# Rebalancing of the trunk kernel's block boundaries: second weight split on GpSimd, joined sums of squares, shifted residual adds, later table loads

A Trainium2 kernel in raw Bass, reviewed for correctness before it was run.

## The reference

~~~python
import math
import jax
import jax.numpy as jnp
from jax import lax
import numpy as np
D_MODEL = 1024
BATCH = 1
SEQ = 512
DEPTH = 2
HEAD_DIM = 64
A_HEADS = 8
A_WIDTH = A_HEADS * HEAD_DIM
DILATED_PATTERNS = ((128, 1), (512, 4), (2048, 16))
DIL_BLOCK = 128
DIFF_HEADS = 4
DIFF_QK_WIDTH = 2 * DIFF_HEADS * HEAD_DIM
DIFF_V_DIM = 2 * HEAD_DIM
DIFF_V_WIDTH = DIFF_HEADS * DIFF_V_DIM
Q_BLOCK = 128
ATT_IN_WIDTH = 3 * A_WIDTH + 2 * DIFF_QK_WIDTH + DIFF_V_WIDTH
ATT_MIX_WIDTH = A_WIDTH + DIFF_V_WIDTH
ROPE_THETA = 10000.0
HGRN_EXPAND = 128
HGRN_HEADS = D_MODEL // HGRN_EXPAND
HGRN_KEY_DIM = HGRN_EXPAND
HGRN_VAL_DIM = D_MODEL // HGRN_HEADS
HGRN_FORGET_WIDTH = HGRN_HEADS * HGRN_KEY_DIM
HGRN_VAL_WIDTH = HGRN_HEADS * HGRN_VAL_DIM
REC_IN_WIDTH = 2 * HGRN_FORGET_WIDTH + 2 * HGRN_VAL_WIDTH
REC_MIX_WIDTH = HGRN_VAL_WIDTH
HGRN_CHUNK = 64
FFN_HIDDEN = (8 * D_MODEL + 3 * 256 - 1) // (3 * 256) * 256
N_ATT_LAYERS = (DEPTH + 1) // 2
N_REC_LAYERS = DEPTH // 2
NORM_EPS = 1e-6
NEG_INF = -1e30
kernel_name = 'hybrid_dilated_diff_hgrn2_trunk'
def rms_norm(x, gain):
    xf = x.astype(jnp.float32)
    y = xf * lax.rsqrt(jnp.mean(xf * xf, axis=-1, keepdims=True) + NORM_EPS)
    return (y * gain.astype(jnp.float32)).astype(x.dtype)
def rope_tables(seq_len, dim):
    inv_freq = ROPE_THETA ** (-jnp.arange(0, dim, 2, dtype=jnp.float32) / dim)
    ang = jnp.arange(seq_len, dtype=jnp.float32)[:, None] * inv_freq[None, :]
    return jnp.cos(ang), jnp.sin(ang)
def apply_rope(x, cos, sin):
    xf = x.astype(jnp.float32)
    x1, x2 = jnp.split(xf, 2, axis=-1)
    out = jnp.concatenate([x1 * cos - x2 * sin, x2 * cos + x1 * sin], axis=-1)
    return out.astype(x.dtype)
def split_heads(t, n_heads, head_dim):
    b, s, _ = t.shape
    return t.reshape(b, s, n_heads, head_dim).transpose(0, 2, 1, 3)
def merge_heads(t):
    b, h, s, d = t.shape
    return t.transpose(0, 2, 1, 3).reshape(b, s, h * d)
def dilated_window_attention(q, k, v, window, dilation):
    b, h, s, d = q.shape
    span = window // dilation
    L = s // dilation
    nb = -(-L // DIL_BLOCK)
    Lp = nb * DIL_BLOCK
    def to_blocks(t):
        t = t.reshape(b, h, L, dilation, d).transpose(0, 1, 3, 2, 4)
        t = jnp.pad(t, ((0, 0), (0, 0), (0, 0), (0, Lp - L), (0, 0)))
        return t.reshape(b, h, dilation, nb, DIL_BLOCK, d)
    qb, kb, vb = to_blocks(q), to_blocks(k), to_blocks(v)
    def with_prev(t):
        prev = jnp.pad(t, ((0, 0), (0, 0), (0, 0), (1, 0), (0, 0), (0, 0)))[:, :, :, :-1]
        return jnp.concatenate([prev, t], axis=4)
    kc, vc = with_prev(kb), with_prev(vb)
    scores = jnp.einsum('bhrnqd,bhrnkd->bhrnqk', qb, kc).astype(jnp.float32) * (d ** -0.5)
    qi = jnp.arange(DIL_BLOCK)[:, None]
    ki = jnp.arange(2 * DIL_BLOCK)[None, :] - DIL_BLOCK
    rel = qi - ki
    key_idx = jnp.arange(nb)[:, None, None] * DIL_BLOCK + ki[None]
    mask = (rel >= 0) & (rel <= span) & (key_idx >= 0)
    scores = jnp.where(mask, scores, NEG_INF)
    lse = jax.nn.logsumexp(scores, axis=-1)
    probs = jnp.exp(scores - lse[..., None])
    out = jnp.einsum('bhrnqk,bhrnkd->bhrnqd', probs, vc.astype(jnp.float32))
    def from_blocks(t):
        t = t.reshape(b, h, dilation, Lp, t.shape[-1])[:, :, :, :L]
        return t.transpose(0, 1, 3, 2, 4).reshape(b, h, s, t.shape[-1])
    return from_blocks(out), from_blocks(lse[..., None])[..., 0]
def longnet_attention(q, k, v):
    outs, lses = [], []
    for window, dilation in DILATED_PATTERNS:
        o, l = dilated_window_attention(q, k, v, window, dilation)
        outs.append(o)
        lses.append(l)
    weights = jax.nn.softmax(jnp.stack(lses), axis=0)
    return jnp.einsum('pbhs,pbhsd->bhsd', weights, jnp.stack(outs)).astype(q.dtype)
def differential_attention(q, k, v, lam):
    b, h2, s, d = q.shape
    h = h2 // 2
    nb = s // Q_BLOCK
    q_blocks = q.reshape(b, h2, nb, Q_BLOCK, d).transpose(2, 0, 1, 3, 4)
    key_pos = jnp.arange(s)
    vf = v.astype(jnp.float32)
    def one_block(args):
        q_blk, blk_idx = args
        sc = jnp.einsum('bhqd,bhkd->bhqk', q_blk, k).astype(jnp.float32) * (d ** -0.5)
        q_pos = blk_idx * Q_BLOCK + jnp.arange(Q_BLOCK)
        sc = jnp.where(key_pos[None, :] <= q_pos[:, None], sc, NEG_INF)
        p = jax.nn.softmax(sc, axis=-1).reshape(b, h, 2, Q_BLOCK, s)
        w = p[:, :, 0] - lam * p[:, :, 1]
        return jnp.einsum('bhqk,bhkd->bhqd', w, vf)
    out = lax.map(one_block, (q_blocks, jnp.arange(nb)))
    return out.transpose(1, 2, 0, 3, 4).reshape(b, h, s, v.shape[-1])
def attention_mixer(h, w_in, lambda_params, subln_gain, w_out, lambda_init, cos, sin):
    proj = h @ w_in
    cuts = [A_WIDTH, 2 * A_WIDTH, 3 * A_WIDTH, 3 * A_WIDTH + DIFF_QK_WIDTH,
            3 * A_WIDTH + 2 * DIFF_QK_WIDTH]
    qa, ka, va, qd, kd, vd = jnp.split(proj, cuts, axis=-1)
    qa = apply_rope(split_heads(qa, A_HEADS, HEAD_DIM), cos, sin)
    ka = apply_rope(split_heads(ka, A_HEADS, HEAD_DIM), cos, sin)
    oa = longnet_attention(qa, ka, split_heads(va, A_HEADS, HEAD_DIM))
    qd = apply_rope(split_heads(qd, 2 * DIFF_HEADS, HEAD_DIM), cos, sin)
    kd = apply_rope(split_heads(kd, 2 * DIFF_HEADS, HEAD_DIM), cos, sin)
    lp = lambda_params.astype(jnp.float32)
    lam = jnp.exp(jnp.sum(lp[0] * lp[1])) - jnp.exp(jnp.sum(lp[2] * lp[3])) + lambda_init
    od = differential_attention(qd, kd, split_heads(vd, DIFF_HEADS, DIFF_V_DIM), lam)
    od = rms_norm(od, subln_gain) * (1.0 - lambda_init)
    mixed = jnp.concatenate([merge_heads(oa), merge_heads(od).astype(h.dtype)], axis=-1)
    return mixed @ w_out
def hgrn2_chunkwise(q, k, v, log_f):
    b, h, s, kd = q.shape
    vd = v.shape[-1]
    n = s // HGRN_CHUNK
    def chunks(t):
        return t.reshape(b, h, n, HGRN_CHUNK, t.shape[-1]).transpose(2, 0, 1, 3, 4)
    causal = jnp.tril(jnp.ones((HGRN_CHUNK, HGRN_CHUNK), dtype=bool))[:, :, None]
    def step(state, inp):
        qc, kc, vc, gc = inp
        bcum = jnp.cumsum(gc, axis=2)
        inter = jnp.einsum('bhtk,bhkv->bhtv', qc * jnp.exp(bcum), state)
        diff = bcum[:, :, :, None, :] - bcum[:, :, None, :, :]
        decay = jnp.where(causal, jnp.exp(jnp.where(causal, diff, 0.0)), 0.0)
        attn = jnp.einsum('bhtk,bhsk,bhtsk->bhts', qc, kc, decay)
        intra = jnp.einsum('bhts,bhsv->bhtv', attn, vc)
        b_last = bcum[:, :, -1]
        state = jnp.exp(b_last)[..., None] * state + jnp.einsum(
            'bhsk,bhsv->bhkv', kc * jnp.exp(b_last[:, :, None, :] - bcum), vc)
        return state, inter + intra
    state0 = jnp.zeros((b, h, kd, vd), jnp.float32)
    _, out = lax.scan(step, state0, (chunks(q), chunks(k), chunks(v), chunks(log_f)))
    return out.transpose(1, 2, 0, 3, 4).reshape(b, h, s, vd)
def hgrn2_mixer(h, w_in, lower_bound, g_gain, w_out):
    b, s, _ = h.shape
    proj = h @ w_in
    q, f, i, g = jnp.split(proj, [HGRN_FORGET_WIDTH, 2 * HGRN_FORGET_WIDTH,
                                  2 * HGRN_FORGET_WIDTH + HGRN_VAL_WIDTH], axis=-1)
    forget = lower_bound + (1.0 - lower_bound) * jax.nn.sigmoid(f.astype(jnp.float32))
    log_f = jnp.log(forget)
    k = 1.0 - forget
    qf = jax.nn.silu(q.astype(jnp.float32)) * (HGRN_KEY_DIM ** -0.5)
    o = hgrn2_chunkwise(split_heads(qf, HGRN_HEADS, HGRN_KEY_DIM),
                        split_heads(k, HGRN_HEADS, HGRN_KEY_DIM),
                        split_heads(i.astype(jnp.float32), HGRN_HEADS, HGRN_VAL_DIM),
                        split_heads(log_f, HGRN_HEADS, HGRN_KEY_DIM))
    o = o.transpose(0, 2, 1, 3)
    gate = jax.nn.silu(g.astype(jnp.float32)).reshape(b, s, HGRN_HEADS, HGRN_VAL_DIM)
    o = rms_norm(o, g_gain) * gate
    return o.reshape(b, s, REC_MIX_WIDTH).astype(h.dtype) @ w_out
def swiglu_ffn(h, w_in, w_out):
    gate, up = jnp.split(h @ w_in, 2, axis=-1)
    return (jax.nn.silu(gate) * up) @ w_out
def setup_inputs(seed: int = 0) -> dict:
    key = jax.random.key(seed)
    ks = jax.random.split(key, 12)
    def dense(k, shape, fan_in):
        return jax.random.normal(k, shape, jnp.float32) * fan_in ** -0.5
    x = jax.random.normal(ks[0], (BATCH, SEQ, D_MODEL), jnp.float32)
    norm_gains = 1.0 + 0.05 * jax.random.normal(ks[1], (DEPTH, 4, D_MODEL), jnp.float32)
    att_w_in = dense(ks[2], (N_ATT_LAYERS, D_MODEL, ATT_IN_WIDTH), D_MODEL)
    att_lambda = 0.1 * jax.random.normal(ks[3], (N_ATT_LAYERS, 4, HEAD_DIM), jnp.float32)
    att_subln = 1.0 + 0.05 * jax.random.normal(ks[4], (N_ATT_LAYERS, DIFF_V_DIM), jnp.float32)
    att_w_out = dense(ks[5], (N_ATT_LAYERS, ATT_MIX_WIDTH, D_MODEL), ATT_MIX_WIDTH)
    rec_w_in = dense(ks[6], (N_REC_LAYERS, D_MODEL, REC_IN_WIDTH), D_MODEL)
    rec_lower_bounds = 0.5 * jax.random.normal(ks[7], (N_REC_LAYERS, HGRN_FORGET_WIDTH), jnp.float32)
    rec_gnorm = 1.0 + 0.05 * jax.random.normal(ks[8], (N_REC_LAYERS, HGRN_VAL_DIM), jnp.float32)
    rec_w_out = dense(ks[9], (N_REC_LAYERS, REC_MIX_WIDTH, D_MODEL), REC_MIX_WIDTH)
    ffn_w_in = dense(ks[10], (DEPTH, D_MODEL, 2 * FFN_HIDDEN), D_MODEL)
    ffn_w_out = dense(ks[11], (DEPTH, FFN_HIDDEN, D_MODEL), FFN_HIDDEN)
    return {'x': x, 'norm_gains': norm_gains, 'att_w_in': att_w_in, 'att_lambda': att_lambda,
            'att_subln': att_subln, 'att_w_out': att_w_out, 'rec_w_in': rec_w_in,
            'rec_lower_bounds': rec_lower_bounds, 'rec_gnorm': rec_gnorm, 'rec_w_out': rec_w_out,
            'ffn_w_in': ffn_w_in, 'ffn_w_out': ffn_w_out}
def reference(x, norm_gains, att_w_in, att_lambda, att_subln, att_w_out, rec_w_in,
              rec_lower_bounds, rec_gnorm, rec_w_out, ffn_w_in, ffn_w_out):
    cos, sin = rope_tables(x.shape[1], HEAD_DIM)
    lb_p = jax.nn.softmax(rec_lower_bounds.astype(jnp.float32), axis=0)
    lower_bounds = jnp.cumsum(lb_p, axis=0) - lb_p[0]
    for layer in range(DEPTH):
        gains = norm_gains[layer]
        j = layer // 2
        h = rms_norm(x, gains[0])
        if layer % 2 == 0:
            lambda_init = 0.8 - 0.6 * math.exp(-0.3 * layer)
            m = attention_mixer(h, att_w_in[j], att_lambda[j], att_subln[j], att_w_out[j],
                                lambda_init, cos, sin)
        else:
            m = hgrn2_mixer(h, rec_w_in[j], lower_bounds[j], rec_gnorm[j], rec_w_out[j])
        x = x + rms_norm(m, gains[1])
        h = rms_norm(x, gains[2])
        x = x + rms_norm(swiglu_ffn(h, ffn_w_in[layer], ffn_w_out[layer]), gains[3])
    return x
_drawn_inputs = setup_inputs
def setup_inputs(seed=0):
    import zlib
    import numpy as np
    out = dict(_drawn_inputs(seed))
    spreads = {}
    factors = {'att_lambda': 6.858}
    for name, (base, spread) in spreads.items():
        noise = np.random.default_rng([zlib.crc32(name.encode()), seed]).standard_normal(out[name].shape)
        drawn = base * np.exp(spread * noise) if base else spread * noise
        out[name] = jnp.asarray(drawn.astype(out[name].dtype))
    for name, factor in factors.items():
        out[name] = (out[name] * factor).astype(out[name].dtype)
    return out
~~~

## The kernel before

This version passed the check below.

Parts that the change does not touch are left out, as marked.

~~~python
from contextlib import ExitStack
import numpy as np
import concourse.bass as bass
from concourse import mybir
P = 128
F32 = mybir.dt.float32
F32R = mybir.dt.float32r
U8 = mybir.dt.uint8
ALU = mybir.AluOpType
ACT = mybir.ActivationFunctionType
AXX = mybir.AxisListType.X
D = 1024
T = 512
KT = D // P
TT = T // P
HD = 64
SCALE = HD ** -0.5
FFN = 2816
FT = FFN // P
UC = 256
EPS = 1e-6
LAMBDA_INIT = 0.8 - 0.6 * float(np.exp(-0.3 * 0.0))
BIG = 1e30
CH = 128
LEVELS = (64, 32, 16, 8, 4, 2, 1)
NL = len(LEVELS)
EXP_LN = "natural_log_exp_and_others"
ATT_IN = 0
ATT_OUT = ATT_IN + 12
FFN_IN = (ATT_OUT + 4, ATT_OUT + 4 + 22 + 12 + 16 + 4)
FFN_OUT = (FFN_IN[0] + 22, FFN_IN[1] + 22)
REC_IN = FFN_OUT[0] + 12
REC_OUT = REC_IN + 16
UNITS = FFN_OUT[1] + 12
C_GAIN, C_SUB, C_GN, C_LB, C_ALL = 0, 64, 65, 66, 74
class Steps:
    def __init__(self, sem, names):
        self.sem, self.names, self.k = sem, names, 0
        self.at = {n: k + 1 for k, n in enumerate(names)}
        assert len(self.at) == len(names)
    def wait(self, eng, name, i=0):
        eng.wait_ge(self.sem, i * len(self.names) + self.at[name])
    def done(self, ins, name):
        assert self.names[self.k % len(self.names)] == name, (name, self.names[self.k % len(self.names)])
        self.k += 1
        ins.then_inc(self.sem, 1)
def trunk(nc, x, norm_gains, att_w_in, att_lambda, att_subln, att_w_out, rec_w_in,
          rec_lower_bounds, rec_gnorm, rec_w_out, ffn_w_in, ffn_w_out,
          cos_t, sin_t, mask_a, mask_b, ident_in, level_masks, out):
    with ExitStack() as ctx:
        def sb(name, shape, dt=F32):
            return ctx.enter_context(nc.sbuf_tensor(name, shape, dt))
        def sem(name):
            return ctx.enter_context(nc.semaphore(name))
        def phase(*items):
            with ExitStack() as e:
                return [e.enter_context(nc.sbuf_tensor(n, s, d)) for n, s, d in items]
        bank = [ctx.enter_context(nc.psum_tensor(f"bank{i}", [P, T], F32)) for i in range(8)]
# ... lines 59 to 61 left out
        mix_ffn = sb("mix_ffn", [P, KT, T])
        raw = sb("raw", [P, 2, 8, UC])
        whi = sb("whi", [P, 2, 8, UC], F32R)
        wlo = sb("wlo", [P, 2, 8, UC], F32R)
        ident = sb("ident", [P, P])
        ones = sb("ones", [P, P])
        eps_col = sb("eps_col", [P, 1])
        one_col = sb("one_col", [P, 1])
# ... lines 70 to 78 left out
        (msq,) = (sb("msq", [P, T]),)
        (rope, vtok, qk_st, mskA, mskB, cosr, sinr, rtmp, prob, probT, rsum, nmax, rinv, oss,
         lam_s) = phase(
             ("rope", [P, 4, 2, 2, T], F32), ("vtok", [P, TT, D], F32),
             ("qk_st", [P, 2, 2, T], F32), ("mskA", [P, T], F32), ("mskB", [P, T], F32),
             ("cosr", [P, T], F32), ("sinr", [P, T], F32), ("rtmp", [P, 4, T], F32),
             ("prob", [P, 8, T], F32), ("probT", [P, 2, T], F32),
             ("rsum", [P, 4, 4], F32), ("nmax", [P, 4, 4], F32), ("rinv", [P, 4, 4], F32),
             ("oss", [P, 3, TT], F32), ("lam_s", [P, 8], F32))
        x_in, _skip, lam_in, colsrc = phase(
            ("x_in", [P, TT, D], F32), ("_skip", [P, TT, D], F32), ("lam_in", [P, 4, HD], F32),
            ("colsrc", [P, P], F32))
        _skip, sqs = phase(("_first", [P, KT, T], F32), ("sqs", [P, KT, T], F32))
        by_block = lambda ap: ap.rearrange("p (i d) -> p i d", i=TT)
        oA = [by_block(ap) for ap in (sq_ring[:, 0, :], sq_ring[:, 1, :], xsq[:, :], msq[:, :])]
# ... lines 94 to 118 left out
        rmask_ready = sem("rmask_ready")
        ident_in_sem, small_in, rope_in, masks_in, rmask_in = (
            sem("ident_in"), sem("small_in"), sem("rope_in"), sem("masks_in"), sem("rmask_in"))
        setup = sem("setup")
        colsT, colsR = sem("colsT"), sem("colsR")
# ... lines 124 to 127 left out
        x_sq = sem("x_sq")
        x_sumA, x_sumB = sem("x_sumA"), sem("x_sumB")
        x_odd = sem("x_odd")
        stat_mm, stat_ln, r_ready = sem("stat_mm"), sem("stat_ln"), sem("r_ready")
# ... lines 132 to 156 left out
        def weight_rows(w, k0, nk, col):
            return w.rearrange("(k p) n -> p k n", p=P)[:, k0:k0 + nk, bass.ds(col, UC)]
        def load(sp, pair, slot, src):
            if not (isinstance(pair, int) and pair == 0):
                sp.wait_ge(w_lo, pair * 2 + (slot - 1))
            nk = src.shape[1]
            sp.dma_start(raw[:, slot, 0:nk, :], src).then_inc(raw_in[slot], 16)
        def of_unit(w, slot, halves, part):
            if not halves:
                v = w[:, slot, :, :]
                return v if part is None else v[:, 4 * part:4 * part + 4, :]
            v = w[:, slot, :, :].rearrange("p k n -> p (k n)")
            if w is raw:
                v = v.rearrange("p (kh a x) -> p a kh x", a=2, x=HD // 2)
            else:
                v = v.rearrange("p (a kh x) -> p a kh x", a=2, x=HD // 2)
            n = v.shape[2] // 2
            return v if part is None else v[:, :, n * part:n * part + n, :]
        def split_hi(act, pair, slot, halves=False, part=None):
            if isinstance(pair, int) and pair * 2 + slot >= UNITS:
                return
            if not (isinstance(pair, int) and pair == 0):
                act.wait_ge(unit_done, pair * 2 + (slot - 1))
            act.wait_ge(raw_in[slot], pair * 16 + 16)
            a = nc.scalar.activation(of_unit(whi, slot, halves, part), of_unit(raw, slot, halves, part), ACT.Copy)
            if part != 0:
                a.then_inc(w_hi, 1)
        def split_lo(dve, pair, slot, halves=False, part=None):
            if isinstance(pair, int) and pair * 2 + slot >= UNITS:
                return
            dve.wait_ge(w_hi, pair * 2 + slot + 1)
            v = nc.vector.tensor_tensor(of_unit(wlo, slot, halves, part), of_unit(raw, slot, halves, part),
                                        fview(of_unit(whi, slot, halves, part)), ALU.subtract)
            if part != 0:
                v.then_inc(w_lo, 1)
        def unit_features(pe, pair, slot, nk, hi, lo, banks, k0=0, first=True, last=True,
                          rope_cols=False, ready=None, free=None, w0=0, part=False):
            pe.wait_ge(w_lo, pair * 2 + slot + 1)
            if free is not None:
                pe.wait_ge(*free)
            for k in range(nk):
                if ready is not None:
                    pe.wait_ge(ready[0], ready[1] + k0 + k + 1)
                for m in range(2):
                    if rope_cols:
                        pick = lambda w: w[:, slot].rearrange("p k n -> p (k n)")[:, (m * KT + w0 + k) * P:(m * KT + w0 + k + 1) * P]
                    else:
                        pick = lambda w: w[:, slot, w0 + k, m * P:(m + 1) * P]
                    o = bank[banks + m][:, :]
                    nc.tensor.matmul(o, pick(whi), hi[:, k0 + k, :], start=first and k == 0, stop=False)
                    nc.tensor.matmul(o, pick(whi), lo[:, k0 + k, :], start=False, stop=False)
                    mm = nc.tensor.matmul(o, pick(wlo), hi[:, k0 + k, :], start=False,
                                          stop=last and k == nk - 1)
            if not part:
                mm.then_inc(unit_done, 1)
        def unit_tokens(pe, pair, slot, banks, ready=None, free=None, ks=range(KT)):
            pe.wait_ge(w_lo, pair * 2 + slot + 1)
            if free is not None:
                pe.wait_ge(*free)
            for k in ks:
                if ready is not None:
                    pe.wait_ge(ready[0], ready[1] + k + 1)
                for t in range(TT):
                    o = bank[banks + t // 2][:, (t % 2) * UC:(t % 2 + 1) * UC]
                    a_hi, a_lo = (a[:, k, t * P:(t + 1) * P] for a in (act_hi, act_lo))
                    nc.tensor.matmul(o, a_hi, whi[:, slot, k, :], start=k == 0 and t % 2 == 0,
                                     stop=False, skip_group_check=True)
                    nc.tensor.matmul(o, a_lo, whi[:, slot, k, :], start=False, stop=False,
                                     skip_group_check=True)
                    mm = nc.tensor.matmul(o, a_hi, wlo[:, slot, k, :], start=False,
                                          stop=k == KT - 1, skip_group_check=True)
            if ks[-1] == KT - 1:
                mm.then_inc(unit_done, 1)
        def gain(row, c):
            return cols[:, C_GAIN + row * KT + c:C_GAIN + row * KT + c + 1]
        def tile_act(act, b, c):
            act.wait_ge(x_new, KT * b + c + 1)
            nc.scalar.activation(act_hi[:, c, :], xres[:, c, :], ACT.Copy, scale=gain(2 * b, c)).then_inc(x_hi, 1)
            nc.scalar.activation(sqs[:, c, :], xres[:, c, :], ACT.Square).then_inc(x_sq, 1)
        def tile_lo(dve, b, c):
            dve.wait_ge(x_hi, KT * b + c + 1)
            nc.vector.scalar_tensor_tensor(out=act_lo[:, c, :], in0=xres[:, c, :], scalar=gain(2 * b, c),
                                           in1=fview(act_hi[:, c, :]), op0=ALU.mult,
                                           op1=ALU.subtract).then_inc(x_lo, 1)
        def squares_sum(eng, engine, b, first, done):
            for c in range(first + 1, first + 4):
                eng.wait_ge(x_sq, KT * b + c + 1)
                if c > first + 1:
                    eng.wait_ge(done, 3 * b + c - first - 1)
                engine.tensor_tensor(sqs[:, first, :], sqs[:, first, :], sqs[:, c, :], ALU.add).then_inc(done, 1)
        def stat_pe(pe, b):
            pe.wait_ge(x_sumA, 3 * (b + 1))
            pe.wait_ge(x_sumB, 3 * (b + 1))
            for c in (0, 4):
                nc.tensor.matmul(bank[4][:, :], ones[:, :], sqs[:, c, :], start=c == 0, stop=c == 4)
            for t in range(TT):
                for c in (0, 4):
                    mm = nc.tensor.matmul(bank[5][:, t:t + 1], sqs[:, c, t * P:(t + 1) * P], ones[:, 0:1],
                                          start=c == 0, stop=c == 4)
            mm.then_inc(stat_mm, 1)
        def stat_act(act, b):
            act.wait_ge(stat_mm, b + 1)
            nc.scalar.activation(ln_tmp[:, :], bank[4][:, :], ACT.Ln, scale=1.0 / D, bias=eps_col[:, :])
            nc.scalar.activation(lnT_tmp[:, :], bank[5][:, 0:TT], ACT.Ln, scale=1.0 / D,
                                 bias=eps_col[:, :]).then_inc(stat_ln, 1)
            act.wait_ge(stat_ln, b + 1)
            nc.scalar.activation(rB[:, :], ln_tmp[:, :], ACT.Exp, scale=-0.5)
            nc.scalar.activation(rT[:, :], lnT_tmp[:, :], ACT.Exp, scale=-0.5).then_inc(r_ready, 1)
        def mixer_evac_act(act, b, mix, unit, tile, banks):
            act.wait_ge(unit_done, unit + 1)
            for m in range(2):
                if not (isinstance(tile, int) and tile == 0):
                    act.wait_ge(m_acc, tile + (9 * (b - 1) + m))
                nc.scalar.activation(sq_ring[:, m, :], bank[banks + m][:, :], ACT.Square).then_inc(m_evac, 1)
            for m in range(2):
                nc.scalar.activation(mix[:, bass.ds(tile + m, 1), :].rearrange("p a t -> p (a t)"),
                                     bank[banks + m][:, :], ACT.Copy).then_inc(m_copy, 1)
        def mixer_zero_dve(dve, b):
            if b > 1:
                dve.wait_ge(m_mm, b - 1)
            nc.vector.memset(msq[:, :], 0.0).then_inc(m_acc, 1)
        def mixer_sum_dve(dve, b, tile):
            for m in range(2):
                dve.wait_ge(m_evac, tile + (KT * (b - 1) + m + 1))
                dve.wait_ge(m_acc, tile + (9 * (b - 1) + m + 1))
                nc.vector.tensor_tensor(msq[:, :], msq[:, :], sq_ring[:, m, :], ALU.add).then_inc(m_acc, 1)
        def sum_bank(b):
            return bank[6 if b == 1 else 4][:, :]
        def post_pe(pe, b):
            pe.wait_ge(m_acc, 9 * b)
            nc.tensor.matmul(sum_bank(b), ones[:, :], msq[:, :], start=True, stop=True).then_inc(m_mm, 1)
        NEXT = {1: FFN_IN[0], 2: REC_IN, 3: FFN_IN[1]}
        def post_act(act, b):
            if b < 4:
                split_hi(act, NEXT[b] // 2, 1)
            act.wait_ge(m_mm, b)
            nc.scalar.activation(ln_tmp[:, :], sum_bank(b), ACT.Ln, scale=1.0 / D,
                                 bias=eps_col[:, :]).then_inc(m_ln, 1)
            act.wait_ge(m_ln, b)
            nc.scalar.activation(rM[:, :], ln_tmp[:, :], ACT.Exp, scale=-0.5).then_inc(rM_ready, 1)
            if b < 4:
                for c in range(KT):
                    tile_act(act, b, c)
        def post_add(eng, engine, b, mix, c, done):
            eng.wait_ge(m_scaled, KT * (b - 1) + c + 1)
            engine.tensor_tensor(xres[:, c, :], xres[:, c, :], mix[:, c, :], ALU.add).then_inc(done, 1)
        def post_dve(dve, b, mix):
            if b < 4:
                split_lo(dve, NEXT[b] // 2, 1)
            dve.wait_ge(rM_ready, b)
            dve.wait_ge(m_copy, KT * b)
            for c in range(KT + 2):
                if c < KT:
                    nc.vector.scalar_tensor_tensor(out=mix[:, c, :], in0=mix[:, c, :], scalar=gain(2 * b - 1, c),
                                                   in1=rM[:, :], op0=ALU.mult, op1=ALU.mult).then_inc(m_scaled, 1)
                    if c == 0 or b == 4 and c % 2 == 0:
                        post_add(dve, nc.vector, b, mix, c, x_new)
                if c >= 2 and b < 4:
                    tile_lo(dve, b, c - 2)
            if b < 4:
                squares_sum(dve, nc.vector, b, 0, x_sumA)
        def post_pool(pool, b, mix):
            for c in range(1, KT, 2 if b == 4 else 1):
                post_add(pool, nc.gpsimd, b, mix, c, x_odd if b == 4 else x_new)
            if b < 4:
                squares_sum(pool, nc.gpsimd, b, 4, x_sumB)
        block = ctx.enter_context(nc.Block())
        @block.sync
        def _(sp):
            for t in range(TT):
                sp.dma_start(x_in[:, t, :], x[0, t * P:(t + 1) * P, :]).then_inc(x_in_sem[t], 16)
            w = att_w_in[0]
            def stage(h, slot, into):
                r, q = h % 4, h % 2
                for half in range(2):
                    d = HD * q + 32 * half
                    sp.dma_start(qk_st[d:d + 32, slot, :, :],
                                 rope[32 * r:32 * r + 32, h // 4, :, half, :]).then_inc(into, 16)
            def att_load(u):
                if u < 12:
                    col = (0, 512, 256, 768, 1024, 1280, 1536, 2048, 2560, 1792, 2304, 2816)[u]
                    load(sp, u // 2, u % 2, weight_rows(w, 0, KT, col))
                else:
                    load(sp, u // 2, u % 2, weight_rows(att_w_out[0], 0, KT, (u - ATT_OUT) * UC))
# ... lines 341 to 417 left out
        H_STEPS_T = ["diag0", "diag1"] + [f"lev{l}_{a}" for l in range(4) for a in range(2)] + ["keT0", "keT1"] \
            + [f"lev{l}_{a}" for l in range(4, NL) for a in range(2)] + ["u0", "u1", "o0", "o1"]
        H_STEPS_S = ["diag0", "diag1"] + [f"lev{l}_{a}" for l in range(NL) for a in range(2)]
        EV = ["forget", "key", "scan", "dke", "qgate", "d0", "d1", "mq0", "d2", "mq1", "d3",
              "mq2", "mq3", "d4", "d5", "mq4", "d6", "mq5", "mq6"]
        EA = ["fe", "fl", "fs", "qe", "ql", "g", "qs", "eb", "ebl", "eke"] \
# ... lines 424 to 433 left out
        FV = ["g0", "g1", "u0", "h0", "u1", "h1", "lo0", "lo1"]
        FA = ["s0", "s1", "hi0", "hi1"]
        fvs = [Steps(v, FV) for v in ffn_v]
        fas = [Steps(v, FA) for v in ffn_a]
        A_ITEMS, ITEMS = 32, 48
# ... lines 439 to 448 left out
        UNIT_K = ((0, 1), (2, 3), (4,), (5, 6), (7,), ())
# ... lines 450 to 453 left out
        ROPE_UNITS = {0: (0, 0), 1: (0, 1), 2: (1, 0), 3: (1, 1), 6: (2, 0), 7: (2, 1), 9: (3, 0), 10: (3, 1)}
        ROPE_AT = {u: n for n, u in enumerate(ROPE_UNITS)}
        V_UNITS = (4, 5, 8, 11)
        HI_AT = {0: 7, 5: 8, 11: 9, 17: 10, 23: 11, 33: 12, 40: 13}
# ... lines 458 to 462 left out
        OUT_AT = {39: 0, 40: 1, 41: 2, 42: 3, 43: 4, 45: 5}
        OUT_BANK = (6, 7, 6, 7, 3, 3, 3, 3)
        def copied(eng, m):
            if m >= A_ITEMS:
                eng.wait_ge(pT_act, 24 + m - A_ITEMS + 1)
            elif m % 4 == 3:
                eng.wait_ge(pT_dve, m // 4 + 1)
            else:
                eng.wait_ge(pT_act, 3 * (m // 4) + m % 4 + 1)
        @block.tensor
        def _(pe):
            mm = nc.tensor.matmul
            tr = nc.tensor.transpose
            pe.wait_ge(ident_in_sem, 16)
            pe.wait_ge(small_in, 16 * 5)
# ... lines 478 to 487 left out
            pe.wait_ge(lam_v, 3)
            mm(bank[6][:, 0:1], ones[0:1, :], lam_s[0:1, 4:5], start=True, stop=True).then_inc(lam_t, 1)
            for u in range(4):
                unit_features(pe, u // 2, u % 2, KT, act_hi, act_lo, 2 * (u % 2), rope_cols=True,
                              ready=(x_lo, 0) if u == 0 else None,
                              free=(x_new, 8) if u < 2 else (qk_evac, u - 1))
                if u == 0:
                    stat_pe(pe, 0)
            def scores(n):
# ... lines 497 to 501 left out
                else:
                    slot = (head + 1) % 2
                    if i == 0 and sub == 0:
                        pe.wait_ge(qd_in[slot], 64 * (head // 2 + 1))
                if n >= 3:
                    pe.wait_ge(neg_done, n - 2)
                h = slice(HD * sub, HD * sub + HD)
                mm(bank[n % 3][:, 0:(i + 1) * P], qk_st[h, slot, 0, i * P:(i + 1) * P],
                   qk_st[h, slot, 1, 0:(i + 1) * P], start=True, stop=True).then_inc(sc_done, 1)
            def transposes(m):
                if m < A_ITEMS:
# ... lines 513 to 524 left out
            def values(m):
# ... lines 526 to 540 left out
                for k in range(i + 1):
                    last = mm(bank[4 + h % 2][:, i * width:(i + 1) * width], probT[:, m % 2, k * P:(k + 1) * P],
                              vtok[:, k, col:col + width], start=k == 0, stop=k == i)
                last.then_inc(pv_done, 1)
# ... lines 545 to 559 left out
            def output_part(u, k):
                unit_features(pe, ATT_OUT // 2, u, 1, act_hi, act_lo, (6, 0)[u], ready=(oa_lo, 0), k0=k, w0=k,
                              first=k == 0, last=k == 7, part=k < 7, free=((oa_lo, 4), (neg_done, 64))[u] if k == 0 else None)
            for u in (4, 5):
                unit_tokens(pe, u // 2, u % 2, 4 + 2 * (u % 2), free=((r_ready, 1), (lam_v, 4))[u - 4])
# ... lines 565 to 569 left out
            for m in range(ITEMS):
                unit, ks = unit_of_step(m)
                half = 0
                def projections(ks):
                    for k in ks:
# ... lines 575 to 578 left out
                        if unit in ROPE_AT:
                            unit_features(pe, unit // 2, unit % 2, 1, act_hi, act_lo, 6, k0=k, w0=k, first=k == 0,
                                          last=k == KT - 1, rope_cols=True, free=free, part=k < KT - 1)
                        else:
                            unit_tokens(pe, unit // 2, unit % 2, 6, free=free, ks=(k,))
# ... lines 584 to 606 left out
            def out_projection(base, ready, b):
                for u in range(2 if base == ATT_OUT else 0, 4):
                    unit_features(pe, base // 2 + u // 2, u % 2, KT, act_hi, act_lo,
                                  2 * (u % 2) + (2 if base == ATT_OUT else 0),
                                  ready=ready if u == 0 else None,
                                  free=(m_copy, KT * (b - 1) + 2 * (u - 1)) if u >= 2 and base != ATT_OUT else None)
                post_pe(pe, b)
            def ffn(layer):
                b = 1 + 2 * layer
                fv = fvs[layer]
                def pair(i):
                    peeled = isinstance(i, int)
                    for s in range(2):
                        unit_features(pe, i + FFN_IN[layer] // 2, s, KT, act_hi, act_lo, 2 * s,
                                      ready=(x_lo, KT * b) if peeled and s == 0 else None,
                                      free=None if peeled else (fv.sem, i * len(fv.names) - (len(fv.names) - fv.at["g1" if s == 0 else "u1"])))
                        if peeled and s == 0:
                            stat_pe(pe, b)
                pair(0)
                with pe.Fori(1, FFN // UC) as i:
                    pair(i)
                with pe.Fori(0, 2) as i:
                    for v in range(6):
# ... lines 630 to 638 left out
                        unit_features(pe, i * 3 + (FFN_OUT[layer] // 2 + v // 2), v % 2, nk, hid_hi, hid_lo,
                                      2 * m, k0=8 * kc, first=kc == 0, last=kc == 2)
                post_pe(pe, b + 1)
            out_projection(ATT_OUT, (oa_lo, 0), 1)
# ... lines 643 to 653 left out
            def heads(j):
                ev.wait(pe, "qgate", j)
                for a in range(2):
                    for c in range(TT):
                        cs = slice(c * P, (c + 1) * P)
                        last = mm(bank[6 + a][:, cs], k_sb[:, a, cs], q_sb[:, a, cs], start=True, stop=True)
                    ht.done(last, f"diag{a}")
                for l in range(NL):
# ... lines 662 to 667 left out
                    for a in range(2):
# ... lines 669 to 672 left out
                        for c in range(TT):
                            m = m_sb[:, l % 4, a, c * P:(c + 1) * P]
                            last = mm(bank[6 + a][:, c * P:(c + 1) * P], m, m, start=True, stop=True)
                        ht.done(last, f"lev{l}_{a}")
                for a in range(2):
                    hk.wait(pe, f"keT{a}", j)
                    for c in range(3):
                        last = mm(bank[4 + a][:, c * P:(c + 1) * P], keT[:, a, c, :],
                                  rv[:, c, bass.ds(j * UC + a * P, P)], start=True, stop=True)
                    ht.done(last, f"u{a}")
                for a in range(2):
# ... lines 684 to 686 left out
                    for c in range(TT):
                        cs = slice(c * P, (c + 1) * P)
                        last = mm(bank[6 + a][:, cs], att[:, a, cs], rv[:, c, bass.ds(j * UC + a * P, P)],
                                  start=True, stop=c == 0)
                        if c:
                            last = mm(bank[6 + a][:, cs], qb_sb[:, a, cs], state[:, a, c - 1, :],
                                      start=False, stop=True)
                    ht.done(last, f"o{a}")
                hk.wait(pe, "ocopy1", j)
# ... lines 696 to 714 left out
            for u in range(4):
                gated_transposes(u)
            out_projection(REC_OUT, (gT_lo, 0), 3)
            ffn(1)
            for c in range(KT):
                if c % 2:
                    pe.wait_ge(x_odd, c // 2 + 1)
                else:
                    pe.wait_ge(x_new, 4 * KT + c // 2 + 1)
                b = (0, 1, 2, 3, 5, 6, 7, 4)[c]
                for t in range(TT):
                    last = tr(bank[b][:, t * P:(t + 1) * P], xres[:, c, t * P:(t + 1) * P], ident[:, :])
                last.then_inc(yT_done, 1)
        @block.gpsimd
        def _(pool):
            g = nc.gpsimd
            g.memset(ones[:, :], 1.0)
            g.memset(eps_col[:, :], EPS)
            g.memset(one_col[:, :], 1.0).then_inc(setup, 1)
            squares_sum(pool, g, 0, 0, x_sumA)
            squares_sum(pool, g, 0, 4, x_sumB)
            for n, (p, s) in enumerate(ROPE_UNITS.values()):
                pool.wait_ge(rope_mul, 2 * (n + 1))
                g.tensor_tensor(rope[:, p, s, 0, :], rtmp[:, 0, :], rtmp[:, 3, :], ALU.subtract).then_inc(rope_out, 1)
                g.tensor_tensor(rope[:, p, s, 1, :], rtmp[:, 1, :], rtmp[:, 2, :], ALU.add).then_inc(rope_out, 1)
            post_pool(pool, 1, mix_att)
            post_pool(pool, 2, mix_ffn)
            pool.wait_ge(r_ready, 3)
            g.memset(rzero[:, :], 1.0).then_inc(setup, 1)
            pool.wait_ge(setup, 2)
            g.memset(rzero[:, :].rearrange("p (c t) -> p c t", t=CH)[:, :, 0:1], 0.0).then_inc(setup, 1)
            def level_keys(j):
                def scaled(x, e, src, decay):
                    ea.wait(pool, decay, j)
                    v = lambda ap: ap.rearrange("p a t -> p (a t)")
                    ep.done(g.tensor_tensor(v(e[:, :, :]), v(e[:, :, :]), v(src[:, :, :]), ALU.mult), x)
                for l, L in enumerate(LEVELS):
                    if l == 4:
                        scaled("ke", ke_sb, k_sb, "eke")
                    ea.wait(pool, f"es{l}", j)
                    if l >= 4:
                        ht.wait(pool, f"lev{l - 4}_1", j)
                    elif not isinstance(j, int):
                        ht.wait(pool, f"lev{l + 4 if l < 3 else 3}_1", j - 1)
                    v = lambda ap: ap.rearrange("p a t -> p (a t)").rearrange("p (b h t) -> p b h t", h=2, t=L)[:, :, 0, :]
                    ep.done(g.tensor_tensor(v(m_sb[:, l % 4]), v(e_sb[:, l % 2]), v(k_sb[:, :, :]), ALU.mult), f"mk{l}")
                scaled("qb", qb_sb, q_sb, "eb")
            level_keys(0)
            with pool.Fori(1, 4) as j:
                level_keys(j)
            post_pool(pool, 3, mix_rec)
            post_pool(pool, 4, mix_ffn)
        @block.scalar
        def _(act):
            A = nc.scalar.activation
            act.preload_act_table_set(EXP_LN)
            act.dma_start(ident[:, :], ident_in).then_inc(ident_in_sem, 16)
            act.dma_start(colsrc[C_GAIN:C_GAIN + 64, :], norm_gains.rearrange("l n (k p) -> (l n k) p", p=P)).then_inc(small_in, 16)
            act.dma_start(colsrc[C_SUB:C_SUB + 1, :], att_subln).then_inc(small_in, 16)
            act.dma_start(colsrc[C_GN:C_GN + 1, :], rec_gnorm).then_inc(small_in, 16)
            act.dma_start(colsrc[C_LB:C_LB + 8, :], rec_lower_bounds.rearrange("a (h p) -> (a h) p", p=P)).then_inc(small_in, 16)
            act.dma_start(lam_in[0:1, :, :], att_lambda).then_inc(small_in, 16)
            act.dma_start(cosr[:, :], cos_t).then_inc(rope_in, 16)
            act.dma_start(sinr[:, :], sin_t).then_inc(rope_in, 16)
            act.dma_start(mskA[:, :], mask_a).then_inc(masks_in, 16)
            act.dma_start(mskB[:, :], mask_b).then_inc(masks_in, 16)
            act.wait_ge(colsT, 1)
            A(cols[:, :], bank[7][:, 0:C_ALL], ACT.Copy).then_inc(colsR, 1)
            act.wait_ge(colsR, 1)
            for c in range(KT):
                tile_act(act, 0, c)
                if c == 1:
                    split_hi(act, 0, 0, True)
            act.wait_ge(lam_v, 2)
            A(lam_s[0:1, 2:4], lam_s[0:1, 0:2], ACT.Exp).then_inc(lam_a, 1)
            def evac_qk(u, banks):
                n = ROPE_AT[u]
                act.wait_ge(unit_done, u + 1)
                if n:
                    act.wait_ge(rope_out, 2 * n)
                for h in range(2):
                    last = A(rtmp[:, h, :], bank[banks + h][:, :], ACT.Copy)
                last.then_inc(qk_evac, 1)
            split_hi(act, 0, 1, True)
            stat_act(act, 0)
            for u in range(4):
                split_hi(act, (u + 2) // 2, u % 2, u + 2 in ROPE_AT)
                evac_qk(u, 2 * (u % 2))
            def tokens_evac(u, unit, dst, base, count, stat, banks, tiles=range(TT)):
                act.wait_ge(r_ready, stat + 1)
                act.wait_ge(unit_done, unit + 1)
                for t in tiles:
                    last = A(dst[:, t, base:base + UC], bank[banks + 2 * (u % 2) + t // 2][:, (t % 2) * UC:(t % 2 + 1) * UC],
                             ACT.Copy, scale=rT[:, t:t + 1])
                last.then_inc(count, 1)
# ... lines 810 to 814 left out
            def copy_pT(m):
                N = (m % 4 + 1) * P
# ... lines 817 to 832 left out
            tokens_evac(0, 4, vtok, 0, v_evac, 0, 4)
            split_hi(act, 3, 0, True)
            for n in range(3):
                exponential(n)
            tokens_evac(1, 5, vtok, UC, v_evac, 0, 4)
            for m in range(ITEMS):
                if m >= A_ITEMS or m % 4 != 3:
                    copy_pT(m)
                for n in scores_of_step(m):
# ... lines 842 to 850 left out
                d, phase_ = divmod(m - A_ITEMS - 4, 4)
                if d >= 0 and phase_ == 0:
                    norm_squares(d)
                elif d >= 0 and phase_ == 2:
                    norm_root(d)
                if m in OUT_AT:
# ... lines 857 to 861 left out
            def out_projection(base, b, mix):
                for u in range(4):
                    if u == 2 or u == 0 and base != ATT_OUT:
                        split_hi(act, base // 2 + u // 2, 1)
                    banks = (6, 0, 2, 4)[u] if base == ATT_OUT else 2 * (u % 2)
# ... lines 867 to 870 left out
            def ffn(layer):
                b = 1 + 2 * layer
                fv, fa = fvs[layer], fas[layer]
                base = FFN_IN[layer] // 2
                def pair(i):
                    if isinstance(i, int):
                        stat_act(act, b)
# ... lines 878 to 883 left out
                    for m in range(2):
                        fv.wait(act, f"h{m}", i)
                        fa.done(A(hid_hi[:, bass.ds(i * 2 + m, 1), :].rearrange("p a t -> p (a t)"),
                                  f_g[:, m, :], ACT.Copy), f"hi{m}")
                pair(0)
                with act.Fori(1, FFN // UC) as i:
                    pair(i)
                act.preload_act_table_set(EXP_LN)
                base = FFN_OUT[layer] // 2
# ... lines 893 to 910 left out
            for u in range(4):
                pair = REC_IN // 2 + u // 2
                if u == 2:
                    split_hi(act, pair, 1)
                if u == 0:
                    stat_act(act, 2)
# ... lines 917 to 919 left out
                if u % 2 == 0:
                    split_hi(act, pair + 1, 0)
            flat = lambda ap: ap.rearrange("p a t -> p (a t)")
            blocks = lambda ap, L: flat(ap).rearrange("p (b h t) -> p b h t", h=2, t=L)
# ... lines 924 to 1002 left out
        def _(dve):
            V = nc.vector
# ... lines 1005 to 1014 left out
            V.tensor_reduce(lam_s[0:1, 0:2], lam_in[0:1, :, :].rearrange("p (a b) d -> p a b d", b=2)[:, :, 0, :],
                            axis=AXX, op=ALU.add).then_inc(lam_v, 1)
            for c in range(KT + 1):
                if c < KT:
# ... lines 1019 to 1025 left out
            STT(out=lam_s[0:1, 4:5], in0=lam_s[0:1, 2:3], scalar=LAMBDA_INIT, in1=lam_s[0:1, 3:4],
                op0=ALU.add, op1=ALU.subtract).then_inc(lam_v, 1)
            dve.wait_ge(lam_t, 1)
            TS(lam_s[:, 5:6], bank[6][:, 0:1], -1.0, None, ALU.mult)
# ... lines 1030 to 1032 left out
            dve.wait_ge(r_ready, 1)
            dve.wait_ge(rope_in, 32)
            TTo(cosr[:, :], cosr[:, :], rB[:, :], ALU.mult)
            TTo(sinr[:, :], sinr[:, :], rB[:, :], ALU.mult).then_inc(rope_tab, 1)
            dve.wait_ge(rope_tab, 1)
            def rotate(u, step):
# ... lines 1039 to 1104 left out
            dve.wait_ge(lam_v, 4)
            dve.wait_ge(masks_in, 32)
            split_lo(dve, 3, 0, True)
            for n in range(3):
# ... lines 1109 to 1147 left out
            def ffn(layer):
                b = 1 + 2 * layer
                fv, fa = fvs[layer], fas[layer]
                base = FFN_IN[layer] // 2
                def pair(i):
                    if isinstance(i, int):
                        dve.wait_ge(r_ready, b + 1)
# ... lines 1155 to 1207 left out
            dve.wait_ge(lb_v, 4)
            TS(lb[:, 4, :], lb[:, 3, :], -1.0, 1.0, ALU.mult, ALU.add).then_inc(lb_v, 1)
            split_lo(dve, REC_IN // 2 + 1, 0)
            split_lo(dve, REC_IN // 2 + 1, 1)
# ... lines 1212 to 1220 left out
            def diff(j, l):
                L = LEVELS[l]
# ... lines 1223 to 1354 left out
def constants():
# ... lines 1356 to 1358 left out
    cos, sin = (np.tile(f(ang).astype(np.float32), (P // half, 1)) for f in (np.cos, np.sin))
# ... lines 1360 to 1368 left out
_INS = ["x", "norm_gains", "att_w_in", "att_lambda", "att_subln", "att_w_out", "rec_w_in",
        "rec_lower_bounds", "rec_gnorm", "rec_w_out", "ffn_w_in", "ffn_w_out"]
def kernel(**inputs):
# ... lines 1372 to 1376 left out
    for name, a in given.items():
        arrays[f"in_{name}"] = a
        args.append(nc.dram_tensor(f"in_{name}", a.shape, mybir.dt.from_np(a.dtype), kind="ExternalInput").ap())
    args.append(nc.dram_tensor("out_0", (1, T, D), F32, kind="ExternalOutput").ap())
# ... lines 1381 to 1383 left out
~~~

## The change

The change shortens the stretch between blocks where the Vector engine holds everything up. GpSimd takes over the low-part weight split of the next block's second unit, and the Vector engine takes one more residual add in return. The two partial sums of squares are joined into one tile, so TensorE runs one fp32 matmul per statistic where it ran two. The rope and mask table loads move behind the first activation tiles on the Scalar queue, since they are needed later than those tiles.

~~~diff
--- before.py
+++ after.py
@@ -180,13 +180,13 @@
             act.wait_ge(raw_in[slot], pair * 16 + 16)
             a = nc.scalar.activation(of_unit(whi, slot, halves, part), of_unit(raw, slot, halves, part), ACT.Copy)
             if part != 0:
                 a.then_inc(w_hi, 1)
-        def split_lo(dve, pair, slot, halves=False, part=None):
+        def split_lo(dve, pair, slot, halves=False, part=None, engine=nc.vector):
             if isinstance(pair, int) and pair * 2 + slot >= UNITS:
                 return
             dve.wait_ge(w_hi, pair * 2 + slot + 1)
-            v = nc.vector.tensor_tensor(of_unit(wlo, slot, halves, part), of_unit(raw, slot, halves, part),
+            v = engine.tensor_tensor(of_unit(wlo, slot, halves, part), of_unit(raw, slot, halves, part),
                                         fview(of_unit(whi, slot, halves, part)), ALU.subtract)
             if part != 0:
                 v.then_inc(w_lo, 1)
         def unit_features(pe, pair, slot, nk, hi, lo, banks, k0=0, first=True, last=True,
@@ -241,19 +241,20 @@
         def squares_sum(eng, engine, b, first, done):
             for c in range(first + 1, first + 4):
                 eng.wait_ge(x_sq, KT * b + c + 1)
                 if c > first + 1:
-                    eng.wait_ge(done, 3 * b + c - first - 1)
+                    eng.wait_ge(done, (4 if first == 0 else 3) * b + c - first - 1)
                 engine.tensor_tensor(sqs[:, first, :], sqs[:, first, :], sqs[:, c, :], ALU.add).then_inc(done, 1)
+        def squares_join(eng, engine, b):
+            eng.wait_ge(x_sumA, 4 * b + 3)
+            eng.wait_ge(x_sumB, 3 * (b + 1))
+            engine.tensor_tensor(sqs[:, 0, :], sqs[:, 0, :], sqs[:, 4, :], ALU.add).then_inc(x_sumA, 1)
         def stat_pe(pe, b):
-            pe.wait_ge(x_sumA, 3 * (b + 1))
-            pe.wait_ge(x_sumB, 3 * (b + 1))
-            for c in (0, 4):
-                nc.tensor.matmul(bank[4][:, :], ones[:, :], sqs[:, c, :], start=c == 0, stop=c == 4)
+            pe.wait_ge(x_sumA, 4 * (b + 1))
+            nc.tensor.matmul(bank[4][:, :], ones[:, :], sqs[:, 0, :], start=True, stop=True)
             for t in range(TT):
-                for c in (0, 4):
-                    mm = nc.tensor.matmul(bank[5][:, t:t + 1], sqs[:, c, t * P:(t + 1) * P], ones[:, 0:1],
-                                          start=c == 0, stop=c == 4)
+                mm = nc.tensor.matmul(bank[5][:, t:t + 1], sqs[:, 0, t * P:(t + 1) * P], ones[:, 0:1],
+                                      start=True, stop=True)
             mm.then_inc(stat_mm, 1)
         def stat_act(act, b):
             act.wait_ge(stat_mm, b + 1)
             nc.scalar.activation(ln_tmp[:, :], bank[4][:, :], ACT.Ln, scale=1.0 / D, bias=eps_col[:, :])
@@ -300,24 +301,25 @@
         def post_add(eng, engine, b, mix, c, done):
             eng.wait_ge(m_scaled, KT * (b - 1) + c + 1)
             engine.tensor_tensor(xres[:, c, :], xres[:, c, :], mix[:, c, :], ALU.add).then_inc(done, 1)
         def post_dve(dve, b, mix):
-            if b < 4:
-                split_lo(dve, NEXT[b] // 2, 1)
             dve.wait_ge(rM_ready, b)
             dve.wait_ge(m_copy, KT * b)
             for c in range(KT + 2):
                 if c < KT:
                     nc.vector.scalar_tensor_tensor(out=mix[:, c, :], in0=mix[:, c, :], scalar=gain(2 * b - 1, c),
                                                    in1=rM[:, :], op0=ALU.mult, op1=ALU.mult).then_inc(m_scaled, 1)
-                    if c == 0 or b == 4 and c % 2 == 0:
+                    if c < 2 and b < 4 or b == 4 and c % 2 == 0:
                         post_add(dve, nc.vector, b, mix, c, x_new)
                 if c >= 2 and b < 4:
                     tile_lo(dve, b, c - 2)
             if b < 4:
                 squares_sum(dve, nc.vector, b, 0, x_sumA)
+                squares_join(dve, nc.vector, b)
         def post_pool(pool, b, mix):
-            for c in range(1, KT, 2 if b == 4 else 1):
+            if b < 4:
+                split_lo(pool, NEXT[b] // 2, 1, engine=nc.gpsimd)
+            for c in range(1, KT, 2) if b == 4 else range(2, KT):
                 post_add(pool, nc.gpsimd, b, mix, c, x_odd if b == 4 else x_new)
             if b < 4:
                 squares_sum(pool, nc.gpsimd, b, 4, x_sumB)
         block = ctx.enter_context(nc.Block())
@@ -732,8 +734,9 @@
             g.memset(eps_col[:, :], EPS)
             g.memset(one_col[:, :], 1.0).then_inc(setup, 1)
             squares_sum(pool, g, 0, 0, x_sumA)
             squares_sum(pool, g, 0, 4, x_sumB)
+            squares_join(pool, g, 0)
             for n, (p, s) in enumerate(ROPE_UNITS.values()):
                 pool.wait_ge(rope_mul, 2 * (n + 1))
                 g.tensor_tensor(rope[:, p, s, 0, :], rtmp[:, 0, :], rtmp[:, 3, :], ALU.subtract).then_inc(rope_out, 1)
                 g.tensor_tensor(rope[:, p, s, 1, :], rtmp[:, 1, :], rtmp[:, 2, :], ALU.add).then_inc(rope_out, 1)
@@ -773,19 +776,19 @@
             act.dma_start(colsrc[C_SUB:C_SUB + 1, :], att_subln).then_inc(small_in, 16)
             act.dma_start(colsrc[C_GN:C_GN + 1, :], rec_gnorm).then_inc(small_in, 16)
             act.dma_start(colsrc[C_LB:C_LB + 8, :], rec_lower_bounds.rearrange("a (h p) -> (a h) p", p=P)).then_inc(small_in, 16)
             act.dma_start(lam_in[0:1, :, :], att_lambda).then_inc(small_in, 16)
-            act.dma_start(cosr[:, :], cos_t).then_inc(rope_in, 16)
-            act.dma_start(sinr[:, :], sin_t).then_inc(rope_in, 16)
-            act.dma_start(mskA[:, :], mask_a).then_inc(masks_in, 16)
-            act.dma_start(mskB[:, :], mask_b).then_inc(masks_in, 16)
             act.wait_ge(colsT, 1)
             A(cols[:, :], bank[7][:, 0:C_ALL], ACT.Copy).then_inc(colsR, 1)
             act.wait_ge(colsR, 1)
             for c in range(KT):
                 tile_act(act, 0, c)
                 if c == 1:
                     split_hi(act, 0, 0, True)
+            act.dma_start(cosr[:, :], cos_t).then_inc(rope_in, 16)
+            act.dma_start(sinr[:, :], sin_t).then_inc(rope_in, 16)
+            act.dma_start(mskA[:, :], mask_a).then_inc(masks_in, 16)
+            act.dma_start(mskB[:, :], mask_b).then_inc(masks_in, 16)
             act.wait_ge(lam_v, 2)
             A(lam_s[0:1, 2:4], lam_s[0:1, 0:2], ACT.Exp).then_inc(lam_a, 1)
             def evac_qk(u, banks):
                 n = ROPE_AT[u]
~~~

## The check

The check is the build for the chip, then a run in the instruction-level simulator with its race detector on. The run must end, and the outputs must be finite and agree with the reference within bounds. The ways it can end:

A. it passes
B. a data race: two accesses to the same memory (SBUF, PSUM or DRAM) that nothing orders, a PSUM bank conflict among them
C. a semaphore race: a wait that different increments can meet, or an increment or clear that is not ordered with a wait and can change what the wait sees
D. deadlock or hang: instructions wait on each other for ever, whether the build finds the cycle, the simulator stops, or the run times out
E. NaN or inf turns up in an output or on the way
F. wrong values: finite, but they differ from the reference by more than the check allows
G. a read of memory that was never written or still holds another tile's data, or an access out of bounds
H. the build refuses the kernel: no space, an operand or instruction that the hardware rules do not allow, or a check of the builder such as low-precision accumulation
I. the chip stops the program with an error

## The review, before the run

**`w_lo`, now incremented by two engines (highest risk).** Previously the boundary units `NEXT[b]` and `NEXT[b]+1` were both split on Vector, so `w_lo` rose in unit order. Now Vector splits `NEXT[b]`, in code not shown, and `post_pool` splits `NEXT[b]+1`. Every consumer reads `w_lo` as "all units below n are split".

For b=1, `NEXT` is 16: Vector owns unit 16 and Pool owns unit 17. Pool's only wait is `dve.wait_ge(w_hi, pair * 2 + slot + 1)`, here `w_hi >= 18`. What stands behind that 18th increment:
- ACT's `split_hi` of unit 17 waits `unit_done >= 16`. That covers PE through unit 15, which needed `w_lo >= 16`, so units 0..15 only.
- It also waits on `raw_in[1]`. That load waited `w_lo >= 16`, which again excludes unit 16.
- ACT's earlier `mixer_evac_act` for tile 6 waits `m_acc >= 6` and `>= 7`. The memset gives 1 and tile k's sum gives k+2, so 7 means tile 5 was summed. If Vector splits unit 16 after that sum, as ACT's split order suggests, nothing is proved.

So Vector's increment for unit 16 and Pool's for unit 17 have no order. SP's load of unit 18 into raw slot 0 waits `w_lo >= 17`, meaning "unit 16 no longer needs raw". Either increment can meet that wait. If Pool's came first, the DMA would overwrite `raw[:, 0]` under Vector's subtract.

The same holds at b=2 (units 50/51, load of 52 waiting for 51). At b=2 unit 50 comes three units after the group of tiles 4 and 5, so `m_acc` can hardly cover it.

By the Trainium skill's GPSIMD reference, a 2048-element fp32 two-input op takes about 2.3 µs on Vector and 4.5 µs on GpSimd. Vector probably wins on the clock and the values would be right, but a detector that follows ordering should object.

The following split, unit 18 on Vector, is ordered. It comes after `tile_lo`, which follows Pool's residual adds through `x_new` and `x_hi`, and those follow Pool's split.

**`x_new`, two engines.** Vector adds c=0,1 and Pool adds c=2..7. Pool's c=2 waits `m_scaled >= 8(b-1)+3`, which Vector issues after its add of c=1. Increments stay ordered. b=4 keeps `x_odd`.

**`x_sumA`/`x_sumB`.** `x_sumA` rises 4 per block. At b=1 the sums wait 5 and 6, the join waits 7, and PE waits 8. `x_sumB` stays at 3 per block. The b=0 increments come from Pool and later ones from Vector, separated by `stat_mm`, ACT and `x_sq`. Safe.

**`sqs` reuse.** The join reads `sqs[:, 4]` before `x_sumA` reaches 4(b+1). PE reads `sqs[:, 0]` before `stat_mm`, and ACT waits on that before the next block's squares. Safe.

**Banks 4 and 5.** Each statistic is now a single `start=True, stop=True` matmul. Columns of bank 5 are complete before the next start. Safe.

**Pool split operands.** `raw`, `whi` and `wlo` are all SBUF. PE's last use of `wlo` slot 1 is covered by `unit_done` through `w_hi`. An F32R output from GpSimd is a small builder risk.

**Moved DMAs.** `cosr`, `sinr` and the masks lie at about 56–64 KiB in the phase region. `x_in`, `sqs`, `lam_in` and `colsrc` end near 33.5 KiB. `rope_in >= 32` and `masks_in >= 32` still guard the readers. Safe.

**Deadlock.** Pool's new wait depends on ACT, PE and SP work that precedes any of Pool's residual adds. The join on Vector comes after every `tile_lo`. No cycle found.

**Numerics.** The only difference is one more fp32 add in place of PSUM accumulation.

Least trusted: `split_lo(pool, NEXT[b] // 2, 1, engine=nc.gpsimd)` sharing `w_lo` with Vector.

A 0.17, B 0.07, C 0.69, D 0.02, E 0.01, F 0.01, G 0.01, H 0.02, I 0.00

Forecast: C.

## The result

The version failed with a semaphore race.

~~~text
SemaphoreRace: Pool (I-5012) increments semaphore 103:w_lo from 51 to 52 and is not ordered after SP (I-8184)'s wait for it >= 51, which can be met by DVE (I-7283) (incremented it to 51) and also by this update: on hardware the wait may pass after either.
~~~

## The repair

A later version passed the same check. Against the failing version:

~~~diff
--- before.py
+++ after.py
@@ -175,23 +175,23 @@
         def split_hi(act, pair, slot, halves=False, part=None):
             if isinstance(pair, int) and pair * 2 + slot >= UNITS:
                 return
             if not (isinstance(pair, int) and pair == 0):
                 act.wait_ge(unit_done, pair * 2 + (slot - 1))
             act.wait_ge(raw_in[slot], pair * 16 + 16)
             a = nc.scalar.activation(of_unit(whi, slot, halves, part), of_unit(raw, slot, halves, part), ACT.Copy)
             if part != 0:
                 a.then_inc(w_hi, 1)
-        def split_lo(dve, pair, slot, halves=False, part=None, engine=nc.vector):
+        def split_lo(dve, pair, slot, halves=False, part=None):
             if isinstance(pair, int) and pair * 2 + slot >= UNITS:
                 return
             dve.wait_ge(w_hi, pair * 2 + slot + 1)
-            v = engine.tensor_tensor(of_unit(wlo, slot, halves, part), of_unit(raw, slot, halves, part),
+            v = nc.vector.tensor_tensor(of_unit(wlo, slot, halves, part), of_unit(raw, slot, halves, part),
                                         fview(of_unit(whi, slot, halves, part)), ALU.subtract)
             if part != 0:
                 v.then_inc(w_lo, 1)
         def unit_features(pe, pair, slot, nk, hi, lo, banks, k0=0, first=True, last=True,
                           rope_cols=False, ready=None, free=None, w0=0, part=False):
             pe.wait_ge(w_lo, pair * 2 + slot + 1)
             if free is not None:
                 pe.wait_ge(*free)
             for k in range(nk):
@@ -296,34 +296,35 @@
             act.wait_ge(m_ln, b)
             nc.scalar.activation(rM[:, :], ln_tmp[:, :], ACT.Exp, scale=-0.5).then_inc(rM_ready, 1)
             if b < 4:
                 for c in range(KT):
                     tile_act(act, b, c)
         def post_add(eng, engine, b, mix, c, done):
             eng.wait_ge(m_scaled, KT * (b - 1) + c + 1)
             engine.tensor_tensor(xres[:, c, :], xres[:, c, :], mix[:, c, :], ALU.add).then_inc(done, 1)
         def post_dve(dve, b, mix):
+            if b < 4:
+                split_lo(dve, NEXT[b] // 2, 1, part=0)
             dve.wait_ge(rM_ready, b)
             dve.wait_ge(m_copy, KT * b)
             for c in range(KT + 2):
                 if c < KT:
                     nc.vector.scalar_tensor_tensor(out=mix[:, c, :], in0=mix[:, c, :], scalar=gain(2 * b - 1, c),
                                                    in1=rM[:, :], op0=ALU.mult, op1=ALU.mult).then_inc(m_scaled, 1)
                     if c < 2 and b < 4 or b == 4 and c % 2 == 0:
                         post_add(dve, nc.vector, b, mix, c, x_new)
                 if c >= 2 and b < 4:
                     tile_lo(dve, b, c - 2)
             if b < 4:
+                split_lo(dve, NEXT[b] // 2, 1, part=1)
                 squares_sum(dve, nc.vector, b, 0, x_sumA)
                 squares_join(dve, nc.vector, b)
         def post_pool(pool, b, mix):
-            if b < 4:
-                split_lo(pool, NEXT[b] // 2, 1, engine=nc.gpsimd)
             for c in range(1, KT, 2) if b == 4 else range(2, KT):
                 post_add(pool, nc.gpsimd, b, mix, c, x_odd if b == 4 else x_new)
             if b < 4:
                 squares_sum(pool, nc.gpsimd, b, 4, x_sumB)
         block = ctx.enter_context(nc.Block())
         @block.sync
         def _(sp):
             for t in range(TT):
                 sp.dma_start(x_in[:, t, :], x[0, t * P:(t + 1) * P, :]).then_inc(x_in_sem[t], 16)
~~~

## Which parts matter

Each of these was run through the same check:

- the repair without its part at lines 184 to 184 (from `def split_lo(dve, pair, slot, halves=False, part=None, engine=nc.vecto`) of the failing version: passed the check
- the repair without its part at lines 305 to 305 (from `dve.wait_ge(rM_ready, b)`) of the failing version: passed the check
- only the part of the repair at lines 188 to 188 (from `v = engine.tensor_tensor(of_unit(wlo, slot, halves, part), of_unit(raw`) of the failing version: deadlocked ("DeadlockException: Deadlock detected! / simulate(): machine quiescent with 24 timeline(s) still parked — deadlock: /   core 0 I-2691: parked on SemWait { wait: SyncWait { sync_type: semaphore, id: 103, ant_name: Some("w_lo"), wait_mode: sem_ge_imm, wait_value: Some(51), wait_reg: None }, receive_overhead_ns: 12 }")
- only the part of the repair at lines 305 to 305 (from `dve.wait_ge(rM_ready, b)`) of the failing version: failed with a data race ("RaceCondition: Single-core race (core 0) / WRITE(wlo) without proper synchronization with prior op WRITE(wlo) which is DVE instruction #362, but this WRITE is only synchronized with DVE instructions through #359. / Prior Instruction I-7066 : DVE TensorTensor wait:S[w_hi]>=18 out=[dt.float32r@wlo_set+2048:[[4096, 128], [1, 1024]]] in=[dt.float32@raw_set+2048:[[4096, 128], [1, 1024]], dt.float32@whi_set+2048:[[4096, 128], [1, 1024]]] op=AluOpType.subtract ")
- only the part of the repair at lines 316 to 316 (from `squares_sum(dve, nc.vector, b, 0, x_sumA)`) of the failing version: failed with a data race ("RaceCondition: Single-core race (core 0) / READ(raw) without proper synchronization with prior op WRITE(raw) that updates raw_in1 to 160, but this READ only waited on raw_in1 >= 144. The prior op is SDMA packets on HWDGE queue of SP (qSPDynamicHW) engines 0,1,2,3,4,5,6,7,8,9,10,11,12,13,14,15 (#55 on engine 0). / Prior Instruction I-153 :  SP DMACopy out=[dt.float32@raw_set+2048:[[4096, 128], [256, 8], [1, 256]], R64[SP_bcreg0_lo:SP_bcreg0_hi]] in=[dt.float32@in_ffn_w_in_set:R[SP_tmp_151][[5632, 128], [720896, 8], [1, 256]], R64[SP_bcreg0_lo:SP_bcreg0_hi")
- only the part of the repair at lines 319 to 320 (from `if b < 4:`) of the failing version: deadlocked ("DeadlockException: Deadlock detected! / simulate(): machine quiescent with 24 timeline(s) still parked — deadlock: /   core 0 I-2691: parked on SemWait { wait: SyncWait { sync_type: semaphore, id: 103, ant_name: Some("w_lo"), wait_mode: sem_ge_imm, wait_value: Some(51), wait_reg: None }, receive_overhead_ns: 12 }")

## Why

**The fault.** The lines at fault are `split_lo(pool, NEXT[b] // 2, 1, engine=nc.gpsimd)` in `post_pool` and `v.then_inc(w_lo, 1)` in `split_lo`. Every wait on `w_lo` in the code shown treats it as a prefix count: a value of n says that units 0 to n−1 are split. That holds only while the increments arrive in unit order. Before the change, one in-order engine, Vector, made them all in the code shown. After it, Pool makes one at each boundary.

**The message in numbers.**
- `ATT_OUT` is 12, `FFN_IN[0]` 16, `FFN_OUT[0]` 38 and `REC_IN` 50. For b=2 Vector splits unit 50 and Pool splits unit 51.
- `load` waits `sp.wait_ge(w_lo, pair * 2 + (slot - 1))`. For unit 52 (pair 26, slot 0) that is 51, meaning that unit 50 no longer needs `raw[:, 0]`.
- Pool waits only for `w_hi` >= 52. ACT's split of unit 51 waits `unit_done` >= 50, so TensorE has finished units 0 to 49. That proves `w_lo` >= 50 and says nothing of Vector's split of unit 50.

In the simulated order Vector raised `w_lo` to 51 and Pool raised it to 52. Nothing forces that order. With `w_lo` at 50, either increment can satisfy SP's wait for 51, which is what the tool reports.

**What repairs it.** Two edits carry the repair. The Pool call is deleted (lines 319 to 320), and the increment goes back to Vector through `split_lo(dve, NEXT[b] // 2, 1, part=1)` (line 316). Unit 51's increment then follows unit 50's in one queue. This is a cure, since the count means a prefix again.

Neither edit stands alone:
- Deletion alone deadlocks at `w_lo` >= 51. Unit 17's increment is missing, so the count runs one behind, and later increments stand in. After unit 50 it is 50. TensorE's unit 50 and the load of unit 52 both need 51. The next increment would be unit 52's, which needs that load.
- Line 316 alone leaves two increments per boundary. The race is on `raw`: a read that waited for `raw_in1` >= 144 (ninth load of slot 1, unit 17) against the load that raises it to 160 (unit 19). This fits Pool's increment releasing the load of unit 19 before Vector has read unit 17.

**The other parts.**
- Line 188 alone deadlocks at the same instruction and value as the deletion. This fits the subtractions requested from Pool's function not taking effect where Vector's stream needs them; the printed text does not prove that. Once the Pool call is gone, and while the signature keeps its default `engine=nc.vector`, line 188 is equivalent to the old line (not run separately).
- The signature edit (line 184) is tidying; the repair passes without it.
- Line 305, `part=0`, adds no increment and has nothing to do with the race. Alone, its write of the first 1024 columns of `wlo` slot 1 races with a later write of `wlo`, by the code Pool's. The repair passes without it, yet by the code shown it is needed for the intended values: otherwise `wlo` for k 0 to 3 keeps an older unit's low parts. The check evidently tolerates that error.

The joined sums, the shifted residual add and the moved loads stay in the repaired version, which passes, so they do not cause the failure by themselves.

**Not settled.** The message names b=2 only. Whether lines left out order units 16 and 17 at b=1, and whether b=3 would also be reported, is not shown.

## On a chip

It could do harm: the Trainium skill's architecture overview says that engines run in parallel and synchronise only through semaphores, so if Pool's increment came first, the load of unit 52 could overwrite `raw[:, 0]` while Vector still subtracts from it for unit 50. That rests on the code and that page. In the simulated run Vector came first, and how often a chip would reverse the order is not shown.

## The review in hindsight

The forecast was right and the mechanism matched. The deciding step was to ask what stands behind Pool's only wait, on `w_hi`, and to find that `unit_done` covers the units before the Vector-owned one but not that unit itself. The review then named the place: "at b=2 (units 50/51, load of 52 waiting for 51)" matches the semaphore values in the message.

One flaw is real. For b=1 the review made the absence of order depend on "If Vector splits unit 16 after that sum", a fact in lines left out, and then wrote flatly that the two increments "have no order". The tool named b=2, so the worked example at b=1 is not confirmed. Working the numbers at b=2, where the review itself judged that `m_acc` "can hardly cover it", would have been firmer.

## What to carry to other kernels

When work that increments a counting semaphore moves to a second engine, list every wait on that semaphore and ask whether each value can be reached by the two engines' increments in either order. A count that means "all units below n are done" needs its increments to arrive in unit order: check whether one in-order engine makes them all in that order, or whether a wait puts the second engine's increment behind the first's. Moving such an increment takes removal and addition together; here removal alone deadlocked and addition alone raced on the buffer. A pass does not prove that every piece of work was done: the repair passed even without half of a low-part split.
